# A change to a kernel

A Trainium2 kernel in raw Bass. Each change is traced through the code before it is run; then its result is given, and at the end why.

## The inputs

From the reference program:

~~~python
D_MODEL = 1024
BATCH = 1
SEQ = 256
DEPTH = 2
D_FF = 2816
DN_HEADS = 4
DN_HEAD_DIM = 128
DN_KEY_DIM = DN_HEADS * DN_HEAD_DIM
DN_VAL_DIM = DN_HEADS * DN_HEAD_DIM
DN_CONV = 4
DN_CHUNK = 64
CV_CHANNELS = 512
CV_KERNEL = 31
MLA_HEADS = 4
MLA_Q_LORA = 384
MLA_KV_LORA = 256
MLA_NOPE = 128
MLA_ROPE = 64
MLA_V = 128
ATTN_BLOCK = 128
ROPE_THETA = 10000.0
N_BRANCHES = 3
DEEPNORM_ALPHA = (2 * DEPTH) ** 0.25
DEEPNORM_BETA = (8 * DEPTH) ** -0.25
NORM_EPS = 1e-5
IN_SIZES = (DN_KEY_DIM, DN_KEY_DIM, DN_VAL_DIM, DN_VAL_DIM, DN_HEADS, DN_HEADS,
            2 * CV_CHANNELS, MLA_Q_LORA, MLA_KV_LORA, MLA_ROPE, N_BRANCHES * D_MODEL)
D_IN = sum(IN_SIZES)
N_MIXERS = 2
CONV_WIDTH = 3
ATTN_GROUPS = ((128, 1), (512, 4), (2048, 16))
N_GROUPS = len(ATTN_GROUPS)
HEADS_PER_GROUP = 5
HEAD_DIM = 64
ATTN_WIDTH = N_GROUPS * HEADS_PER_GROUP * HEAD_DIM
N_EXPERTS = 8
TOP_K = 2
D_FF_EXPERT = 2816
RMS_EPS = 1e-6
N_EVEN = (DEPTH + 1) // 2
N_ODD = DEPTH // 2
def setup_inputs(seed=0):
    out = dict(first_inputs(seed))
    for name, value in second_inputs(seed + 1).items():
        if name != "x":
            out[name + "_2"] = value
    return out
def setup_inputs(seed=0):
    import zlib
    import numpy as np
    out = dict(_drawn_inputs(seed))
    spreads = {}
    factors = {'b_gate': 8.0,
     'dn_a_log': 2.888,
     'dn_norm_w': 18.223,
     'cv_glu_b': 7.794,
     'cv_dw_b': 6.033,
     'cv_ln_g': 8.0,
     'cv_ln_b': 8.0,
     'cv_b_pw2': 4.579,
     'mla_q_norm_w': 8.0,
     'mla_kv_norm_w': 8.0}
    for name, (base, spread) in spreads.items():
        noise = np.random.default_rng([zlib.crc32(name.encode()), seed]).standard_normal(out[name].shape)
        drawn = base * np.exp(spread * noise) if base else spread * noise
        out[name] = jnp.asarray(drawn.astype(out[name].dtype))
    for name, factor in factors.items():
        out[name] = (out[name] * factor).astype(out[name].dtype)
    return out
~~~

## The kernel

This version passes the check below. Parts that the changes do not touch are left out, as marked.

~~~python
from contextlib import ExitStack
import numpy as np
import concourse.bass as bass
from concourse import mybir
F32 = mybir.dt.float32
F32R = mybir.dt.float32r
I32 = mybir.dt.int32
ALU = mybir.AluOpType
ACT = mybir.ActivationFunctionType
AX = mybir.AxisListType
P = 128
SEQ, D, DEPTH = 256, 1024, 2
TT = SEQ // P
KD = D // P
FF, FSTEP = 2816, 256
NS = FF // FSTEP
FB = FSTEP // P
# ... lines 18 to 20 left out
QL, KVL, NOPE, ROPE, VD = 384, 256, 128, 64, 128
HALF = ROPE // 2
# ... lines 23 to 27 left out
MASKED = -1e30
# ... lines 29 to 31 left out
AH, AD, AG, AJ = 15, 64, 3, 5
AW = AH * AD
A_SCALE = AD ** -0.5
DILATIONS = (1, 4, 16)
# ... lines 36 to 38 left out
MOD_COLS = 3 * D // MOD_UNITS
FFN_LAYER = 2 * NS
MIX_USES = 20
# ... lines 42 to 44 left out
TWO_PI = 2 * np.pi
ROUND = 1.5 * 2.0 ** 23
PI_A = 6.28125
PI_B = float((np.array(TWO_PI - PI_A, np.float32).view(np.int32) & np.int32(-4096)).view(np.float32))
PI_C = float(np.float32(TWO_PI - PI_A - PI_B))
PI_SAFE = 3.1415925
# ... lines 51 to 63 left out
SECOND_PANELS = (
# ... lines 65 to 71 left out
E_WIDTH, E_STEPS = 512, 6
E_LOADS = 3 * E_STEPS
E_START = (512, 0, 1024, 1536, 2048, 2560)
# ... lines 75 to 79 left out
E_SLOT = dict(g1=0, u1=1, d0=2, g2=3, u2=0, d1=1, g3=2, u3=3, d2=0, g4=1, u4=2, d3=3, g5=0, u5=4, d4=1, d5=5, g0=2, u0=3)
# ... lines 81 to 98 left out
def build(nc, a, out):
    with ExitStack() as ctx:
# ... lines 101 to 116 left out
        mod_unit = sb("mod_unit", [P, KD * MOD_COLS])
# ... lines 118 to 124 left out
        rows = sb("rows", [P, 2, P])
        pcol = sb("pcol", [P, ROWS])
        dwcol = sb("dwcol", [P, TAPS * CB])
        ident = sb("ident", [P, P])
        ones = sb("ones", [P, P])
        causal = sb("causal", [P, P])
        prefix = sb("prefix", [P, P])
        strict = sb("strict", [P, P])
        same = sb("same", [P, P])
        in_chunk = sb("in_chunk", [P, 2, P])
        level = sb("level", [P, 6, P])
        band = sb("band", [P, AG, 3, P])
        cosine = sb("cosine", [P, 2, TT, HALF])
        sine = sb("sine", [P, 2, TT, HALF])
        mod_col = sb("mod_col", [P, 2 * DEPTH * 24])
        mod_bias = sb("mod_bias", [P, P])
        misc_col = sb("misc_col", [P, 32])
# ... lines 142 to 147 left out
        small = sb("small", [P, 328])
        arena_at = nc.sbuf_base
        arena = sb("arena", [P, 21552])
# ... lines 151 to 154 left out
        banks = ctx.enter_context(nc.psum_tensor("banks", [P, 8, 512], F32))
# ... lines 156 to 167 left out
        def expert_tile(name, rest=False):
            dims = expert_shape(name)
            if name == "d5":
                return v3(mod_rest if rest else mod_sum, 1024, *dims)
            at = E_WORDS // 2 if name == "u5" else E_SLOT[name] * E_WORDS
            return v3(expert_rest if rest else expert_raw, at, *dims)
# ... lines 174 to 252 left out
        passes, first_item, end_item = mod_sum[:, 336:344], mod_sum[:, 344:352], mod_sum[:, 352:360]
# ... lines 254 to 265 left out
        inv_freq = small[:, 160:192]
# ... lines 267 to 279 left out
        const_ready, setup_done, setup_turned = sem("const_ready"), sem("setup_done"), sem("setup_turned")
        pos_ready, col_ready, angle_ready, rope_ready = sem("pos_ready"), sem("col_ready"), sem("angle_ready"), sem("rope_ready")
# ... lines 282 to 288 left out
        mod_summed, mod_col_done = sem("mod_summed"), sem("mod_col_done")
        panel_in = [sem("panel0_in"), sem("panel1_in")]
        panel_used = sem("panel_used")
# ... lines 292 to 321 left out
        diag_ready, grow_done, grow_ready, conv_ready = sem("diag_ready"), sem("grow_done"), sem("grow_ready"), sem("conv_ready")
# ... lines 323 to 331 left out
        expert_in = [gate_in, up_in, down_in, mod_in] + panel_in
        expert_used, expert_hi, expert_lo = gate_done, gate_high, gate_low
        out_ready, stored = sem("out_ready"), sem("stored")
        def expert_done(i, name, before=False):
# ... lines 336 to 338 left out
        def _(sp):
# ... lines 340 to 349 left out
            def down_load(down, n, s):
                sp.wait_ge(down_low, n + s + 1)
                blocks = slice(s * FB, (s + 1) * FB) if isinstance(s, int) else bass.ds(s * FB, FB)
                sp.dma_start(down_w[:], down[:, blocks, :]).then_inc(down_in, 16)
# ... lines 354 to 380 left out
            def panel_load(pieces, use, parity, l=None):
                sp.wait_ge(panel_used, use + 1)
# ... lines 383 to 397 left out
            def param_loads(l):
                def to(at, n, name, pat, **kw):
                    sp.dma_start(rows[at:at + n, 0, :], a[name][bass.ds(l, 1)].rearrange(pat, **kw)).then_inc(param_in, 16)
# ... lines 401 to 415 left out
            sp.dma_start(rows[0:96, 0, :], a["mod_b_2"].rearrange("i j (b p) -> (i j b) p", p=P)).then_inc(setup_row, 16)
            sp.dma_start(rows[96:128, 0, :], a["norm_g_2"].rearrange("i j (b p) -> (i j b) p", p=P)).then_inc(setup_row, 16)
            sp.dma_start(rows[0:8, 1, :], a["c_2"].rearrange("o (b p) -> (o b) p", p=P)).then_inc(setup_row, 16)
            sp.dma_start(rows[8:32, 1, :], a["conv_w_2"][0].rearrange("j (b p) -> (j b) p", p=P)).then_inc(setup_row, 16)
            pos = small[0:2 * TT, 0:P].bitcast(I32)
# ... lines 421 to 423 left out
            with sp.Fori(0, DEPTH) as l:
                n = l * FFN_LAYER
                mod = a["mod_w_2"][bass.ds(l, 1)]
# ... lines 427 to 429 left out
                ffn_loads(of_layer("ffn1_w_gate", l), of_layer("ffn1_w_up", l), of_layer("ffn1_w_down", l), n,
                          (mod[:, 0].rearrange("o (k p) n -> p (o k) n", p=P), l * 2), first_extra)
                for use, (_, pieces) in enumerate(MIXER_PANELS):
                    panel_load(pieces, l * MIX_USES + use, use % 2, l)
                    if use == 4:
                        norm_loads("ln2", l)
                ffn_loads(of_layer("ffn2_w_gate", l), of_layer("ffn2_w_up", l), of_layer("ffn2_w_down", l), n + NS,
                          (mod[:, 1].rearrange("o (k p) n -> p (o k) n", p=P), l * 2 + 1), lambda: norm_loads("ln3", l))
            for use, (name, pieces) in enumerate(SECOND_PANELS):
# ... lines 439 to 444 stand in the diff
                e = sp.value_load(plan[0:1, i:i + 1] if isinstance(i, int) else plan[0:1, bass.ds(i, 1)], min_val=0, max_val=NE - 1)
                return [a[name][0, bass.ds(e, 1)].rearrange("o (k p) n -> p (o k) n", p=P)
                        for name in ("moe_w_gate_2", "moe_w_up_2", "moe_w_down_2")]
            def expert_fetch(i, name, sources):
                s = int(name[1])
                sp.wait_ge(expert_used, E_BASE + expert_done(i, E_AFTER[name], E_ORDER.index(E_AFTER[name]) >= E_ORDER.index(name)))
                source = sources["gud".index(name[0])]
# ... lines 452 to 460 stand in the diff
                    expert_fetch(i, name, sources)
                sources = expert(i + 1)
                for name in E_ORDER[16:]:
                    expert_fetch(i, name, sources)
            sources = expert(last_item)
            for name in E_ORDER[:16]:
                expert_fetch(last_item, name, sources)
            sp.wait_ge(norm_done, (DEPTH * LN_LAYER + 1) * TT)
# ... lines 469 to 474 left out
        def _(pool):
            def keep(tile, op, pattern, base, step, fill):
# ... lines 477 to 490 stand in the diff
            for i in range(6):
                b = 1 << i
                m = P // (2 * b)
                tile = level[:, i, :].rearrange("p (m s r) -> p m s r", s=2, r=b)
                keep(tile, ALU.is_ge, [[-2 * b, m], [0, 2], [0, b]], -b, 1, 0.0)
                keep(tile, ALU.is_ge, [[2 * b, m], [0, 2], [0, b]], 2 * b - 1, -1, 0.0)
            pool.drain()
            nc.gpsimd.memset(prefix[0:CHUNK, CHUNK:], 0.0)
            pool.drain()
            nc.gpsimd.memset(strict[CHUNK:, 0:CHUNK], 0.0)
            pool.drain()
            nc.gpsimd.memset(same[0:CHUNK, CHUNK:], 0.0)
            pool.drain()
            nc.gpsimd.memset(same[CHUNK:, 0:CHUNK], 0.0)
            for half in range(2):
                pool.drain()
                nc.gpsimd.memset(in_chunk[half * CHUNK:(half + 1) * CHUNK, half, :], 1.0)
            pool.drain()
            for i in range(6):
# ... lines 510 to 522 stand in the diff
                nc.gpsimd.tensor_tensor(z, z, norm_row[:].rearrange("p (o v) -> p o v", o=1).to_broadcast([P, TT * HEADS, HD]),
                                        ALU.mult).then_inc(z_scaled, 1)
                pool.wait_ge(lower_ready, l + 1)
                for i in range(1, 6):
                    if i > 1:
# ... lines 528 to 533 stand in the diff
            return nc.tensor.transpose(out, tile, ident[0:k, 0:k])
        def split_mm(out, w, x, start, stop):
            mm(out, w[0], x[0], start=start, stop=False)
# ... lines 537 to 569 left out
        def ffn_down(pe, n, s, first=False, final=False, units=unit_parts, weights=down_parts, width=SEQ):
# ... lines 571 to 597 left out
        def expert_in_pe(pe, i, name, bank, before=False):
# ... lines 599 to 615 left out
        def expert_down_pe(pe, i, s, step):
# ... lines 617 to 619 left out
            blocks = expert_cols(s) // P
# ... lines 621 to 657 left out
                last.then_inc(scattered, 1)
            if not final:
                expert_up_pe(pe, i, 0, at + E_STEPS + 1)
# ... lines 661 to 676 stand in the diff
                for half in range(2):
                    for j in range(4):
# ... lines 679 to 684 stand in the diff
            act.wait_ge(done, n + s + 1)
            for half in halves(tile):
                act_fn(weights[0][:, half, :], tile[:, half, :], ACT.Copy).then_inc(high, 1)
        def halves(tile):
            k = tile.shape[1] // 2
            return slice(0, k), slice(k, 2 * k)
# ... lines 691 to 699 left out
        def turned_act(act, before):
            for t in range(TT):
                act.wait_ge(turned, before + 2 * t + 2)
                act_fn(x_parts[0][:, :, t * P:(t + 1) * P], turned_tile(t), ACT.Copy).then_inc(x_high, 1)
        def x_high_act(act, x=x_parts, width=SEQ):
            act.drain()
            for half in halves(HT):
                act_fn(x[0][:, half, :], HT[:, half, 0:width], ACT.Copy).then_inc(x_high, 1)
        def silu_act(act, n, s, width):
            act.wait_ge(gate_done, n + s + 2)
            act.wait_ge(unit_ready, n + s + 1)
            act_fn(ffn_tmp[:, 0:width], banks[:, 4, 0:width], ACT.Silu).then_inc(silu_done, 1)
        def ffn_act(act, n):
            def step(s, final=False):
# ... lines 714 to 721 left out
                act_fn((last_unit_parts if final else unit_parts)[0], act_t, ACT.Copy).then_inc(unit_high, 1)
# ... lines 723 to 726 left out
        def expert_high_act(act, i, name):
            loads, own = slot_loads(name)
            extra = 1 if E_SLOT[name] in (E_SLOT["g0"], E_SLOT["u0"]) else 0
            act.wait_ge(expert_in[E_SLOT[name]], E_IN[E_SLOT[name]] + (i * loads + own + extra) * 16 + 16)
            act.wait_ge(expert_used, E_BASE + expert_done(i, name) - 3)
            tile, high = expert_tile(name), expert_high(name)
            for half in halves(tile):
                act_fn(high[:, half, :], tile[:, half, :], ACT.Copy).then_inc(expert_hi, 1)
        def expert_silu_act(act, i, s, step, width):
            act.wait_ge(expert_used, E_BASE + expert_done(i, f"g{s}"))
            act.wait_ge(unit_ready, step + 1)
            act_fn(ffn_tmp[:, 0:width], banks[:, 4, 0:width], ACT.Silu).then_inc(silu_done, 1)
        def expert_unit_act(act, s, step):
            blocks = expert_cols(s) // P
            act.wait_ge(turned, E_TURNED + step + 1 - E_AT)
            act_fn(slot_unit_parts[0][:, 0:blocks, :], banks[:, 3, 0:blocks * P].rearrange("p (f c) -> p f c", f=blocks),
                   ACT.Copy).then_inc(unit_high, 1)
        def expert_act(act, i, weigh_act, gathered_act, slots_act, last=False):
# ... lines 745 to 768 left out
        def mod_act(act, m):
            act.wait_ge(mod_col_done, m + 1)
# ... lines 771 to 775 left out
        def ht_act(act, before):
            for i in range(4):
                t, half = i // 2, i % 2
                act.wait_ge(turned, before + i + 1)
                act_fn(HT[:, 4 * half:4 * half + 4, t * P:(t + 1) * P],
                       banks[:, (6, 4)[t] + half, :].rearrange("p (b c) -> p b c", b=4), ACT.Copy).then_inc(ht_ready, 1)
        tt, ts, stt = nc.vector.tensor_tensor, nc.vector.tensor_scalar, nc.vector.scalar_tensor_tensor
# ... lines 783 to 804 left out
        def x_low_vec(dve, f, x=x_parts, width=SEQ):
            for i, half in enumerate(halves(HT)):
                dve.wait_ge(x_high, f * 2 + i + 1)
                tt(x[1][:, half, :], HT[:, half, 0:width], x[0][:, half, :].bitcast(F32), ALU.subtract).then_inc(x_low, 1)
        def turned_vec(dve, f):
            for t in range(TT):
                c = slice(t * P, (t + 1) * P)
                dve.wait_ge(x_high, f * 2 + t + 1)
                tt(x_parts[1][:, :, c], turned_tile(t), x_parts[0][:, :, c].bitcast(F32), ALU.subtract).then_inc(x_low, 1)
# ... lines 814 to 817 left out
        def ffn_vec(dve, n, m=None):
            def step(s, final=False):
# ... lines 820 to 835 left out
                tt(units[1], act_t, units[0].bitcast(F32), ALU.subtract).then_inc(act_ready, 1)
# ... lines 837 to 842 left out
        def expert_low_vec(dve, i, name):
            tile, rest, high = expert_tile(name), expert_tile(name, True), expert_high(name)
            for h, half in enumerate(halves(tile)):
                dve.wait_ge(expert_hi, (E_AT + expert_done(i, name)) * 2 - 1 + h)
                last = tt(rest[:, half, :], tile[:, half, :], high[:, half, :].bitcast(F32), ALU.subtract)
            last.then_inc(expert_lo, 1)
        def expert_unit_vec(dve, i, s, step, width):
            dve.wait_ge(silu_done, step + 2)
            dve.wait_ge(expert_used, E_BASE + expert_done(i, f"u{s}"))
            tt(ffn_tmp[:, E_WIDTH:E_WIDTH + width], ffn_tmp[:, 0:width], banks[:, 5, 0:width], ALU.mult).then_inc(unit_ready, 1)
        def expert_rest_vec(dve, s, step):
            blocks = expert_cols(s) // P
            dve.wait_ge(unit_high, step + 1)
            tt(slot_unit_parts[1][:, 0:blocks, :], banks[:, 3, 0:blocks * P].rearrange("p (f c) -> p f c", f=blocks),
               slot_unit_parts[0][:, 0:blocks, :].bitcast(F32), ALU.subtract).then_inc(act_ready, 1)
        def expert_vec(dve, i, last=False):
# ... lines 859 to 879 left out
        def layer_norm(dve, m, scale, whole):
            for t in range(TT):
# ... lines 882 to 897 left out
                stt(H[:, t, :], H[:, t, :], spread[:, t, 1:2], row_b[:], ALU.mult, ALU.add).then_inc(norm_done, 1)
        def mixer_pe(pe, l):
# ... lines 900 to 910 left out
            def projection(use, first_pair):
                tile = v3(panel_ready(use), 0, KD, PANEL)
                for j in range(2):
# ... lines 914 to 917 left out
                    if j == 1:
                        pe.drain().then_inc(panel_used, 1)
# ... lines 920 to 922 left out
            turn(banks[:, 7, P:P + TAPS * CB], rows[0:TAPS * CB, 1, :]).then_inc(param_turned, 1)
# ... lines 924 to 939 left out
            pe.drain().then_inc(panel_used, 1)
# ... lines 941 to 944 left out
            pe.drain().then_inc(panel_used, 1)
# ... lines 946 to 951 left out
            pe.drain().then_inc(panel_used, 1)
# ... lines 953 to 1084 left out
            pe.drain().then_inc(panel_used, 1)
# ... lines 1086 to 1095 left out
            pe.drain().then_inc(panel_used, 1)
# ... lines 1097 to 1127 left out
            pe.drain().then_inc(panel_used, 1)
# ... lines 1129 to 1165 left out
            pe.drain().then_inc(panel_used, 1)
# ... lines 1167 to 1178 left out
            pe.drain().then_inc(panel_used, 2)
        def mixer_act(act, l):
            def copy(out, src):
                return act_fn(out, src, ACT.Copy)
            def flat(ap):
                return ap.rearrange("p a b -> p (a b)")
            def gate_pair(i):
                act.wait_ge(pair_done, l * 22 + i)
                for half in range(2):
                    b = 2 * (i - 11) + half
# ... lines 1189 to 1194 stand in the diff
            for i in range(6):
                act.wait_ge(pair_done, l * 22 + i + 1)
# ... lines 1197 to 1207 left out
            for i in range(3):
                last = act_fn(flat(conv[:, 4 * i:4 * i + 4, :]), flat(conv[:, 4 * i:4 * i + 4, :]), ACT.Silu)
            last.then_inc(qkv_silu, 1)
            act.wait_ge(z_done, l + 1)
            for t in range(TT):
                last = act_fn(z_tok[:, t, :], banks[:, t, :], ACT.Silu)
# ... lines 1214 to 1330 left out
        def mixer_vec(dve, l):
            def one(ap):
# ... lines 1333 to 1338 stand in the diff
            dve.wait_ge(pair_taken, l * 23 + 6)
            for j in range(4):
                for b in range(12):
                    w = pcol[:, ROW_CONV + 12 * j + b:ROW_CONV + 12 * j + b + 1]
                    if j == 0:
                        ts(conv[:, b, :], raw[:, b, 1:1 + SEQ], w, None, ALU.mult)
                    else:
                        stt(conv[:, b, :], raw[:, b, 1 + j:1 + j + SEQ], w, conv[:, b, :], ALU.mult, ALU.add)
# ... lines 1347 to 1369 left out
            nc.vector.tensor_reduce(tok_sum, qk_sq.rearrange("p a h c -> p (a h) c"), AX.X, ALU.add).then_inc(tok_var, 1)
# ... lines 1371 to 1390 left out
            nc.vector.tensor_copy(small[:, 16:48], banks[:, 0, 0:32]).then_inc(cum_taken, 1)
# ... lines 1392 to 1425 left out
            tt(inv8, one(ident[:]).to_broadcast([P, TT * HEADS, P]), inv8, ALU.subtract).then_inc(inv_start, 1)
# ... lines 1427 to 1438 left out
            for i in range(5):
                for t in range(TT):
# ... lines 1441 to 1445 left out
                    tt(f, f, banks[:, t, :], ALU.subtract).then_inc(step_done, 1)
# ... lines 1447 to 1467 left out
            for c in range(4):
                t, r = c // 2, slice((c % 2) * CHUNK, (c % 2 + 1) * CHUNK)
                if c:
                    dve.wait_ge(read_done, l * 3 + c)
                    tt(v_new[r, t, :, :].rearrange("p h c -> p (h c)"), u_tok[r, t, :, :].rearrange("p h c -> p (h c)"),
                       banks[r, 0, :], ALU.subtract).then_inc(v_new_ready, 1)
# ... lines 1474 to 1494 left out
            nc.vector.tensor_reduce(o_sum, sq8, AX.X, ALU.add).then_inc(o_var, 1)
# ... lines 1496 to 1512 left out
            for t in range(TT):
                q = banks[:, 3, t * SEQ:(t + 1) * SEQ].rearrange("p (h c) -> p h c", h=HEADS)
                k = lora[:, t, QL + KVL:704].rearrange("p (o c) -> p o c", o=1)
                for heads, src, dsts in ((HEADS, q, (q_rot[:, t, :, :],)), (1, k, (k_rot[:, t, 0:1, :], k_rot[:, t, 1:2, :]))):
# ... lines 1517 to 1519 left out
                    part_ = [rope_t[:, i, at:at + heads * HALF].rearrange("p (h c) -> p h c", h=heads) for i in range(4)]
# ... lines 1521 to 1542 left out
            ts(s_max, s_max, -MLA_SCALE, None, ALU.mult).then_inc(max_ready, 1)
# ... lines 1544 to 1550 left out
        NORMS = DEPTH * LN_LAYER
        FFN2 = DEPTH * FFN_LAYER
        FFNS = 2 * DEPTH + 1
        PAIRS, TAKEN = DEPTH * 22, DEPTH * 23
        @block.tensor
        def _(pe):
            for s in (gate_done, up_done, down_done):
                pe.drain().then_inc(s, 1)
            pe.drain().then_inc(panel_used, 2)
# ... lines 1560 to 1575 stand in the diff
                ffn_pe(pe, n + NS, l * 2 + 1)
                pe.wait_ge(norm_done, l * 6 + 7)
                mod_pe(pe, l * 2 + 1)
            def norm_pe(j):
                spin(5, (4, 4, 4, 4)[j])
                for t in range(TT):
                    pe.wait_ge(norm_done, 2 * (NORMS + 1 + j) + t + 1)
                    for q in range(4):
                        for half in range(2):
                            b = 2 * q + half
                            last = turn(banks[:, 4 + q, half * SEQ + t * P:half * SEQ + (t + 1) * P], x_norm[:, t, b * P:(b + 1) * P])
# ... lines 1587 to 1589 left out
                for i in range(2):
                    last = mm(banks[:, i, :], ones[:], diag[:, 4 * i:4 * i + 4, :].rearrange("p b c -> p (b c)"), start=True, stop=True)
                last.then_inc(grow_done, 1)
                pe.wait_ge(ht_ready, 4 * (DEPTH + 1 + j))
# ... lines 1594 to 1598 left out
            for use in range(6):
# ... lines 1600 to 1610 left out
                pe.drain().then_inc(panel_used, 1)
# ... lines 1612 to 1623 left out
            pe.drain().then_inc(panel_used, 2)
# ... lines 1625 to 1628 left out
            for i in range(12):
# ... lines 1630 to 1637 left out
                if t == 1:
                    pe.drain().then_inc(panel_used, 1)
# ... lines 1640 to 1694 left out
            pe.drain().then_inc(panel_used, 2)
# ... lines 1696 to 1702 left out
            for t in range(TT):
                mm(banks[:, 7, t * NE:(t + 1) * NE], prefix[:], chosen[:, t, :], start=True, stop=t == 0)
                if t:
                    mm(banks[:, 7, t * NE:(t + 1) * NE], ones[:], chosen[:, 0, :], start=False, stop=True)
            for t in range(TT):
                mm(banks[:, 7, 16:16 + NE], ones[:], chosen[:, t, :], start=t == 0, stop=t == TT - 1)
            mm(banks[:, 6, 0:P], ones[:], prefix[:], start=True, stop=True).then_inc(counted, 1)
            spin(5, 10)
# ... lines 1711 to 1718 left out
            expert_pe(pe, last_item, True)
        @block.scalar
# ... lines 1721 to 1733 stand in the diff
                turned_act(act, l * 12)
                ffn_act(act, n)
# ... lines 1736 to 1751 left out
            def norm_act(j, high=False):
                rms_act(j)
                for q in range(4):
# ... lines 1755 to 1760 left out
                    if high and q % 2:
                        half = halves(HT)[q // 2]
                        act.drain()
                        act_fn(x_parts[0][:, half, :], HT[:, half, :], ACT.Copy).then_inc(x_high, 1)
                act.wait_ge(grow_done, j + 1)
# ... lines 1766 to 1769 left out
            for i in range(8):
                act.wait_ge(pair_done, PAIRS + i + 1)
                dst = b_conv if i < 4 else c_conv
                act_fn(dst[:, 2 * (i % 4):2 * (i % 4) + 2, :], banks[:, 4 + i % 4, :].rearrange("p (a b) -> p a b", a=2), ACT.Copy).then_inc(pair_taken, 1)
            act.wait_ge(mix_done, DEPTH + 1)
# ... lines 1775 to 1778 left out
            for i in range(12):
# ... lines 1780 to 1783 left out
                act_fn(dst, banks[:, 4 + i % 4, 0:cols], ACT.Copy).then_inc(pair_taken, 1)
# ... lines 1785 to 1813 left out
            def slots_act(i):
                act.wait_ge(down_done, i + FFNS * NS + 2)
                act_fn(slot_out[:, 0:512], banks[:, 0, :], ACT.Copy)
                act.wait_ge(expert_used, E_BASE + expert_done(i, "d5"))
                act_fn(slot_out[:, 512:D], banks[:, 1, :], ACT.Copy).then_inc(slots_taken, 1)
# ... lines 1819 to 1829 stand in the diff
                expert_act(act, i, weigh_act, gathered_act, slots_act)
            expert_act(act, last_item, weigh_act, gathered_act, slots_act, True)
            rms_act(4)
        @block.vector
        def _(dve):
# ... lines 1835 to 1837 left out
            dve.drain().then_inc(norm_done, TT)
            dve.wait_ge(setup_row, 112)
# ... lines 1840 to 1877 stand in the diff
                turned_vec(dve, l * 2)
                ffn_vec(dve, n, l * 2)
# ... lines 1880 to 1886 left out
            def norm_start(j):
                tt(mod_col[:, 24 * j:24 * j + 24], mod_col[:, 24 * j:24 * j + 24], mod_bias[:, 24 * j:24 * j + 24], ALU.add)
                dve.drain()
                stt(mod_scale, mod_col[:, 24 * j + 8:24 * j + 16], 1.0, mod_bias[:, 96 + 8 * j:104 + 8 * j], ALU.add, ALU.mult)
                for b in range(KD):
                    last = ts(diag[:, b, :], ident[:], mod_col[:, 24 * j + 16 + b:24 * j + 17 + b], None, ALU.mult)
                last.then_inc(diag_ready, 1)
            def norm_vec(j):
                for t in range(TT):
# ... lines 1896 to 1898 left out
                    ts(x_norm[:, t, :], H[:, t, :], spread[:, t, 1:2], None, ALU.mult).then_inc(norm_done, 1)
            def residual(j, src, tile=None, whole=None):
# ... lines 1901 to 1903 left out
                for t in range(TT):
                    if t == 0 and tile is not None:
                        dve.wait_ge(tile_done, tile)
                    if t == 1 and whole is not None:
# ... lines 1908 to 1910 left out
                    tt(H[:, t, :], H[:, t, :], ffn_tmp[:], ALU.add)
                    dve.drain().then_inc(var_ready, 1)
# ... lines 1913 to 1918 stand in the diff
                two = slice(2 * i, 2 * i + 2)
                dve.wait_ge(pair_done, PAIRS + 8 + i + 1)
                tt(v_pad[:, two, 4:260], banks[:, 4 + i, :].rearrange("p (a b) -> p a b", a=2), c_conv[:, two, :], ALU.mult)
                for j in range(3):
                    dve.drain()
                    for b in (2 * i, 2 * i + 1):
                        w = misc_col[:, 8 + 8 * j + b:9 + 8 * j + b]
                        if j == 0:
                            ts(conv_o[:, b, :], v_pad[:, b, 2:2 + SEQ], w, None, ALU.mult)
                        else:
                            stt(conv_o[:, b, :], v_pad[:, b, 2 + j:2 + j + SEQ], w, conv_o[:, b, :], ALU.mult, ALU.add)
# ... lines 1930 to 1932 left out
            residual(0, acc, NORMS + 1, (mix_done, DEPTH + 1))
# ... lines 1934 to 1940 left out
            for t in range(TT):
# ... lines 1942 to 1954 left out
                tt(dst[:, :, HALF:], p2, p3, ALU.add).then_inc(a_rotated, 1)
            dve.wait_ge(setup_done, 1)
            for h in range(AH):
                dve.wait_ge(a_scored, h + 1)
                tt(a_s[:, h, :], banks[:, h % 8, 0:3 * P], band[:, h // AJ, :, :].rearrange("p i c -> p (i c)"), ALU.add).then_inc(a_masked, 1)
# ... lines 1960 to 2002 left out
            rank = r_rank.rearrange("p (o e) -> p o e", o=1).to_broadcast([P, TT, NE])
            def first_largest(src, top, hot):
                nc.vector.tensor_reduce(top, src, AX.X, ALU.max)
# ... lines 2006 to 2010 left out
                nc.vector.tensor_reduce(r_top, r_eq, AX.X, ALU.max)
                dve.drain()
                tt(hot, r_eq, wide(r_top, TT, NE), ALU.is_equal)
                dve.drain()
            first_largest(r_log, r_first, r_hot1)
            stt(r_rest, r_hot1, -3e38, r_log, ALU.mult, ALU.add)
            dve.drain()
            first_largest(r_rest, r_second, r_hot2)
            tt(r_exp, r_second, r_first, ALU.subtract).then_inc(route_exp, 1)
            nc.vector.memset(prefix[0:CHUNK, CHUNK:], 1.0)
# ... lines 2021 to 2026 stand in the diff
            dve.drain()
            tt(r_exp, r_exp, r_w1, ALU.mult)
# ... lines 2029 to 2032 left out
            tt(v3(small, 256, TT, NE), r_hot1, r_hot2, ALU.add)
            dve.drain()
            dve.wait_ge(counted, 1)
            nc.vector.tensor_copy(count_up, banks[:, 6, 0:P])
            nc.vector.tensor_copy(counts, banks[:, 7, 16:16 + NE])
# ... lines 2038 to 2043 stand in the diff
            dve.drain()
            nc.vector.tensor_copy(end_item, passes)
# ... lines 2046 to 2049 left out
            tt(first_item, end_item, passes, ALU.subtract)
            def by_item(ap):
                return ap.rearrange("p (i o) -> p i o", o=1).to_broadcast([P, ITEMS, NE])
            def by_expert(ap):
                return ap.rearrange("p (o e) -> p o e", o=1).to_broadcast([P, ITEMS, NE])
            def pick_expert(out_, src):
                tt(item_tmp, item_hot, by_expert(src), ALU.mult)
                dve.drain()
                nc.vector.tensor_reduce(out_, item_tmp, AX.X, ALU.add)
                dve.drain()
            tt(item_tmp, by_item(count_up[:, 0:ITEMS]), by_expert(end_item), ALU.is_gt)
# ... lines 2061 to 2071 left out
            tt(item_pass, count_up[:, 0:ITEMS], item_pass, ALU.subtract)
            dve.drain()
            ts(item_pass, item_pass, -1.0, -float(P), ALU.add, ALU.mult)
# ... lines 2075 to 2078 left out
            def weigh_vec(i):
                for t in range(TT):
                    last = ts(weigh[:, t, :], count_up, mod_sum[:, bass.ds(256 + t * ITEMS + i, 1)], mod_sum[:, bass.ds(288 + t * ITEMS + i, 1)],
                              ALU.is_equal, ALU.mult)
                last.then_inc(weigh_ready, 1)
            def pick_vec(i):
                for t in range(TT):
                    last = ts(pick[:, t, :], count_up, mod_sum[:, bass.ds(256 + t * ITEMS + i, 1)], None, ALU.is_equal)
                last.then_inc(pick_ready, 1)
# ... lines 2088 to 2096 stand in the diff
            expert_unit_vec(dve, -1, 0, E_AT, E_WIDTH)
            def sum_vec(i):
                for t in range(TT):
# ... lines 2100 to 2113 left out
            for t in range(TT):
# ... lines 2115 to 2117 left out
                stt(H[:, t, :], H[:, t, :], spread[:, t, 1:2], row_b[:], ALU.mult, ALU.mult).then_inc(out_ready, 1)
# ... lines 2119 to 2139 left out
~~~

## The check

Each version is built for the chip and then run in the instruction-level simulator with its race detector on. The run must end, and the outputs must be finite and agree with the reference within bounds. A version can fail by a data race, a semaphore race, a deadlock, NaN or inf, wrong values, a read of memory that it has not written, or a refusal by the build. The simulator fills memory that was never written with NaN and refuses most reads of bytes that still belong to an earlier tile.

## Change 1, to the kernel above

~~~diff
--- before.py
+++ after.py
@@ -439,6 +439,12 @@
                 panel_load(pieces, DEPTH * MIX_USES + use, use % 2)
                 if name == "conv_out" and use == 7:
                     ffn_loads(by_k(a["ffn_w_gate_2"][0]), by_k(a["ffn_w_up_2"][0]), by_k(a["ffn_w_down_2"][0]), DEPTH * FFN_LAYER)
+            first = [a[name][0, 0:1].rearrange("o (k p) n -> p (o k) n", p=P) for name in ("moe_w_gate_2", "moe_w_up_2")]
+            c = slice(E_START[0], E_START[0] + E_WIDTH)
+            sp.wait_ge(panel_used, 2 + DEPTH * MIX_USES + len(SECOND_PANELS))
+            sp.dma_start(expert_tile("g0"), first[0][:, :, c]).then_inc(expert_in[E_SLOT["g0"]], 16)
+            sp.wait_ge(grow_done, 4)
+            sp.dma_start(expert_tile("u0"), first[1][:, :, c]).then_inc(expert_in[E_SLOT["u0"]], 16)
             sp.wait_ge(plan_ready, 1)
             last_item = sp.value_load(plan[0:1, ITEMS:ITEMS + 1], min_val=3, max_val=ITEMS - 2)
             def expert(i):
@@ -452,9 +458,6 @@
                 c = slice(E_START[s], E_START[s] + expert_cols(s))
                 src = source[:, c.start // P:c.stop // P, :] if name[0] == "d" else source[:, :, c]
                 sp.dma_start(expert_tile(name), src).then_inc(expert_in[E_SLOT[name]], 16)
-            first = expert(0)
-            sp.dma_start(expert_tile("g0"), first[0][:, :, E_START[0]:E_START[0] + E_WIDTH]).then_inc(expert_in[E_SLOT["g0"]], 16)
-            sp.dma_start(expert_tile("u0"), first[1][:, :, E_START[0]:E_START[0] + E_WIDTH]).then_inc(expert_in[E_SLOT["u0"]], 16)
             with sp.Fori(0, last_item) as i:
                 sources = expert(i)
                 for name in E_ORDER[:16]:
@@ -477,14 +480,14 @@
                 pool.drain()
                 nc.gpsimd.affine_select(out=tile, in_=tile, pattern=pattern, compare_op=op, fill=fill, base=base,
                                         channel_multiplier=step)
-            for tile, value in ((ident, 0.0), (ones, 1.0), (causal, 0.0), (prefix, 1.0), (strict, 1.0), (same, 1.0),
-                                (in_chunk, 0.0), (level, 1.0)):
+            nc.gpsimd.memset(ident[:], 0.0)
+            keep(ident[:], ALU.not_equal, [[-1, P]], 0, 1, 1.0)
+            pool.drain().then_inc(const_ready, 1)
+            for tile, value in ((ones, 1.0), (causal, 0.0), (prefix, 1.0), (strict, 1.0), (same, 1.0), (in_chunk, 0.0), (level, 1.0)):
                 nc.gpsimd.memset(tile[:], value)
             nc.gpsimd.memset(glu_pad[:, :, 0:32], 0.0)
             for j in range(HALF):
                 nc.gpsimd.memset(small[:, 160 + j:161 + j], float(np.float32(10000.0) ** np.float32(-j / HALF)))
-            keep(ident[:], ALU.not_equal, [[-1, P]], 0, 1, 1.0)
-            pool.drain().then_inc(const_ready, 1)
             keep(causal[:], ALU.is_ge, [[-1, P]], 0, 1, MASKED)
             keep(prefix[:], ALU.is_ge, [[1, P]], 0, -1, 0.0)
             keep(strict[:], ALU.is_ge, [[-1, P]], -1, 1, 0.0)
@@ -510,13 +513,6 @@
                 b = 1 << i
                 nc.gpsimd.memset(level[:, i, :].rearrange("p (m s r) -> p m s r", s=2, r=b)[:, :, 1, :], 0.0)
             pool.drain().then_inc(const_ready, 1)
-            pool.wait_ge(angle_ready, 1)
-            nc.gpsimd.memset(band[:, 0, :, :], 0.0)
-            keep(band[:, 0, 1, :], ALU.is_ge, [[1, P]], 0, -1, MASKED)
-            for g in range(AG):
-                for i in (0, 2):
-                    keep(band[:, g, i, :], ALU.is_ge, [[-1, P]], 0, 1, MASKED)
-            pool.drain().then_inc(setup_done, 1)
             with pool.Fori(0, DEPTH) as l:
                 pool.wait_ge(z_taken, l + 1)
                 z = z_tok.rearrange("p t (h v) -> p (t h) v", h=HEADS)
@@ -528,6 +524,13 @@
                         pool.wait_ge(turn_done, l * 10 + 2 * (i - 1))
                     nc.gpsimd.tensor_tensor(part.rearrange("p t h c -> p (t h) c"), lower.rearrange("p t h c -> p (t h) c"),
                                             level[:, i:i + 1, :].to_broadcast([P, TT * HEADS, P]), ALU.mult).then_inc(part_ready, 1)
+            pool.wait_ge(angle_ready, 1)
+            nc.gpsimd.memset(band[:, 0, :, :], 0.0)
+            keep(band[:, 0, 1, :], ALU.is_ge, [[1, P]], 0, -1, MASKED)
+            for g in range(AG):
+                for i in (0, 2):
+                    keep(band[:, g, i, :], ALU.is_ge, [[-1, P]], 0, 1, MASKED)
+            pool.drain().then_inc(setup_done, 1)
         mm = nc.tensor.matmul
         def turn(out, tile):
             k = tile.shape[0]
@@ -661,16 +664,16 @@
         def spin(bank, n):
             for _ in range(n):
                 mm(banks[:, bank, :], ident[:], level[:, 0:4, :].rearrange("p i c -> p (i c)"), start=True, stop=True)
-        def mod_pe(pe, m):
+        def mod_pe(pe, m, blocks=range(24)):
             pe.wait_ge(mod_summed, m + 1)
-            for b in range(24):
+            for b in blocks:
                 last = mm(banks[:, 0, b:b + 1], mod_sum[:, b * P:(b + 1) * P], ones[:, 0:1], start=True, stop=True)
-            last.then_inc(mod_col_done, 1)
+            if blocks[-1] == 23:
+                last.then_inc(mod_col_done, 1)
         def turn_h(pe, done, mod=None, fill=0):
             for t in range(TT):
                 if t == 1 and mod is not None:
-                    spin(5, 1)
-                    mod_pe(pe, mod)
+                    mod_pe(pe, mod, range(16))
                 elif t == 1 and fill:
                     spin(5, fill)
                 pe.wait_ge(norm_done, done + t + 1)
@@ -679,6 +682,8 @@
                         b = 4 * half + j
                         last = turn(banks[:, (6, 4)[t] + half, j * P:(j + 1) * P], H[:, t, b * P:(b + 1) * P])
                     last.then_inc(turned, 1)
+            if mod is not None:
+                mod_pe(pe, mod, range(16, 24))
         act_fn = nc.scalar.activation
         def panel_high(act, n, s, landed_, done, tile, weights, high):
             act.wait_ge(landed_, (n + s) * 16 + 16)
@@ -1189,6 +1194,9 @@
                     last = act_fn(gates[:, b, :], banks[:, 4 + i % 4, half * SEQ:(half + 1) * SEQ], ACT.Sigmoid,
                                   bias=pcol[:, ROW_GATE + b:ROW_GATE + b + 1])
                 last.then_inc(pair_taken, 1)
+            act.wait_ge(rope_ready, 2 * l + 1)
+            act_fn(sine.rearrange("p s t c -> p (s t c)"), arena[:, 0:P], ACT.Sin)
+            act_fn(cosine.rearrange("p s t c -> p (s t c)"), arena[:, P:2 * P], ACT.Sin)
             act.wait_ge(param_turned, l + 1)
             copy(pcol[:, 0:ROWS], banks[:, 7, 0:ROWS])
             copy(dwcol[:, 0:TAPS * CB], banks[:, 7, P:P + TAPS * CB]).then_inc(param_ready, 1)
@@ -1333,6 +1341,28 @@
                 return ap.rearrange("p (o c) -> p o c", o=1)
             def th(ap):
                 return ap.rearrange("p (t h) -> p t h", t=TT)
+            dve.wait_ge(const_ready, 2)
+            angle, other, turns = arena[:, 0:P], arena[:, P:2 * P], arena[:, 2 * P:3 * P]
+            for i in range(2 * TT):
+                ts(angle[:, i * HALF:(i + 1) * HALF], inv_freq, small[:, 320 + i:321 + i], None, ALU.mult)
+            dve.drain()
+            ts(turns, angle, float(1 / TWO_PI), None, ALU.mult)
+            dve.drain()
+            ts(turns, turns, ROUND, None, ALU.add)
+            dve.drain()
+            ts(turns, turns, ROUND, None, ALU.subtract)
+            for part_ in (PI_A, PI_B, PI_C):
+                dve.drain()
+                stt(angle, turns, -part_, angle, ALU.mult, ALU.add)
+            dve.drain()
+            ts(other, angle, float(np.pi / 2), None, ALU.add)
+            dve.drain()
+            ts(turns, other, float(np.pi), -TWO_PI, ALU.is_gt, ALU.mult)
+            dve.drain()
+            tt(other, other, turns, ALU.add)
+            dve.drain()
+            ts(arena[:, 0:2 * P], arena[:, 0:2 * P], PI_SAFE, -PI_SAFE, ALU.min, ALU.max)
+            dve.drain().then_inc(rope_ready, 2)
             nc.vector.memset(raw[:, :, 0:4], 0.0)
             dve.drain()
             dve.wait_ge(param_ready, l + 1)
@@ -1560,16 +1590,15 @@
             pe.wait_ge(const_ready, 1)
             pe.wait_ge(setup_row, 112)
             pe.wait_ge(pos_ready, 1)
-            turn(banks[:, 0, 0:P], rows[:, 0, :])
-            turn(banks[:, 0, P:P + 32], rows[0:32, 1, :])
-            turn(banks[:, 0, 160:164], small[0:2 * TT, 192:192 + P]).then_inc(setup_turned, 1)
-            pe.wait_ge(col_ready, 1)
-            pe.wait_ge(const_ready, 2)
+            turn(banks[:, 3, 0:P], rows[:, 0, :])
+            turn(banks[:, 3, P:P + 32], rows[0:32, 1, :])
+            turn(banks[:, 3, 160:164], small[0:2 * TT, 192:192 + P]).then_inc(setup_turned, 1)
             with pe.Fori(0, DEPTH) as l:
                 n = l * FFN_LAYER
                 turn_h(pe, l * 6)
                 ffn_pe(pe, n, l * 2)
                 turn_h(pe, l * 6 + 2, l * 2)
+                pe.wait_ge(const_ready, 2)
                 mixer_pe(pe, l)
                 turn_h(pe, l * 6 + 4, fill=4)
                 spin(0, 2)
@@ -1721,13 +1750,10 @@
         def _(act):
             act.drain().then_inc(silu_done, 1)
             act.wait_ge(setup_turned, 1)
-            act_fn(mod_bias[:], banks[:, 0, 0:P], ACT.Copy)
-            act_fn(misc_col[:, 0:8], banks[:, 0, P:P + 8], ACT.Silu)
-            act_fn(misc_col[:, 8:32], banks[:, 0, P + 8:P + 32], ACT.Copy)
-            act_fn(small[:, 320:324], banks[:, 0, 160:164], ACT.Copy).then_inc(col_ready, 1)
-            act.wait_ge(angle_ready, 1)
-            act_fn(sine.rearrange("p s t c -> p (s t c)"), arena[:, 0:P], ACT.Sin)
-            act_fn(cosine.rearrange("p s t c -> p (s t c)"), arena[:, P:2 * P], ACT.Sin).then_inc(rope_ready, 1)
+            act_fn(mod_bias[:], banks[:, 3, 0:P], ACT.Copy)
+            act_fn(misc_col[:, 0:8], banks[:, 3, P:P + 8], ACT.Silu)
+            act_fn(misc_col[:, 8:32], banks[:, 3, P + 8:P + 32], ACT.Copy)
+            act_fn(small[:, 320:324], banks[:, 3, 160:164], ACT.Copy).then_inc(col_ready, 1)
             with act.Fori(0, DEPTH) as l:
                 n = l * FFN_LAYER
                 gate_act(act, n, 0)
@@ -1819,11 +1845,11 @@
             def weigh_act(i):
                 act.wait_ge(weigh_turned, i + 1)
                 act_fn(weighT.rearrange("p t c -> p (t c)"), banks[:, 2, 0:SEQ], ACT.Copy).then_inc(weigh_taken, 1)
+            expert_high_act(act, -1, "g0")
+            expert_high_act(act, -1, "u0")
             act.wait_ge(plan_ready, 1)
             last_item = act.value_load(plan[0:1, ITEMS:ITEMS + 1], min_val=3, max_val=ITEMS - 2)
             gathered_act(0)
-            expert_high_act(act, -1, "g0")
-            expert_high_act(act, -1, "u0")
             expert_high_act(act, 0, "g1")
             expert_silu_act(act, -1, 0, E_AT, E_WIDTH)
             with act.Fori(0, last_item) as i:
@@ -1840,38 +1866,6 @@
             nc.vector.tensor_copy(small[0:2 * TT, 192:192 + P], small[0:2 * TT, 0:P].bitcast(I32)).then_inc(pos_ready, 1)
             dve.wait_ge(const_ready, 1)
             dve.wait_ge(col_ready, 1)
-            angle, other, turns = arena[:, 0:P], arena[:, P:2 * P], arena[:, 2 * P:3 * P]
-            for i in range(2 * TT):
-                ts(angle[:, i * HALF:(i + 1) * HALF], inv_freq, small[:, 320 + i:321 + i], None, ALU.mult)
-            dve.drain()
-            ts(turns, angle, float(1 / TWO_PI), None, ALU.mult)
-            dve.drain()
-            ts(turns, turns, ROUND, None, ALU.add)
-            dve.drain()
-            ts(turns, turns, ROUND, None, ALU.subtract)
-            for part_ in (PI_A, PI_B, PI_C):
-                dve.drain()
-                stt(angle, turns, -part_, angle, ALU.mult, ALU.add)
-            dve.drain()
-            ts(other, angle, float(np.pi / 2), None, ALU.add)
-            dve.drain()
-            ts(turns, other, float(np.pi), -TWO_PI, ALU.is_gt, ALU.mult)
-            dve.drain()
-            tt(other, other, turns, ALU.add)
-            dve.drain()
-            ts(arena[:, 0:2 * P], arena[:, 0:2 * P], PI_SAFE, -PI_SAFE, ALU.min, ALU.max)
-            for g in (1, 2):
-                r = DILATIONS[g]
-                hot = arena[:, 3 * P + 16 * g:3 * P + 16 * g + r]
-                nc.vector.tensor_reduce(hot, ident[:].rearrange("p (m r) -> p r m", r=r), AX.X, ALU.add)
-                dve.drain()
-                ts(hot, hot, 1.0, -MASKED, ALU.subtract, ALU.mult)
-                dve.drain()
-                nc.vector.tensor_copy(band[:, g, :, :].rearrange("p i (m r) -> p (i m) r", r=r),
-                                      hot.rearrange("p (o r) -> p o r", o=1).to_broadcast([P, 3 * P // r, r]))
-            dve.drain().then_inc(angle_ready, 1)
-            dve.wait_ge(rope_ready, 1)
-            dve.wait_ge(const_ready, 2)
             with dve.Fori(0, DEPTH) as l:
                 n = l * FFN_LAYER
                 gate_vec(dve, n, 0)
@@ -1913,6 +1907,16 @@
             dve.drain().then_inc(var_ready, TT)
             norm_start(0)
             norm_vec(0)
+            for g in (1, 2):
+                r = DILATIONS[g]
+                hot = mod_unit[:, KD * P + 16 * g:KD * P + 16 * g + r]
+                nc.vector.tensor_reduce(hot, ident[:].rearrange("p (m r) -> p r m", r=r), AX.X, ALU.add)
+                dve.drain()
+                ts(hot, hot, 1.0, -MASKED, ALU.subtract, ALU.mult)
+                dve.drain()
+                nc.vector.tensor_copy(band[:, g, :, :].rearrange("p i (m r) -> p (i m) r", r=r),
+                                      hot.rearrange("p (o r) -> p o r", o=1).to_broadcast([P, 3 * P // r, r]))
+            dve.drain().then_inc(angle_ready, 1)
             nc.vector.memset(v_pad[:, :, 0:4], 0.0)
             dve.wait_ge(pair_taken, TAKEN + 8)
             for i in range(4):
@@ -2021,6 +2025,7 @@
             tt(chosen, r_hot1, r_hot2, ALU.add)
             dve.drain().then_inc(chosen_ready, 1)
             dve.wait_ge(route_exp, 2)
+            expert_low_vec(dve, -1, "g0")
             ts(r_w1, r_exp, 1.0, None, ALU.add)
             dve.drain()
             nc.vector.reciprocal(r_w1, r_w1)
@@ -2038,6 +2043,8 @@
             tt(token_rank.rearrange("p t e -> p (t e)"), banks[:, 7, 0:TT * NE], chosen.rearrange("p t e -> p (t e)"), ALU.mult)
             dve.drain()
             ts(passes, counts, 0.0, None, ALU.is_gt)
+            dve.drain()
+            nc.vector.memset(passes[:, 0:1], 1.0)
             ts(more, counts, float(P), None, ALU.is_gt)
             dve.drain()
             tt(passes, passes, more, ALU.add)
@@ -2088,9 +2095,8 @@
             dve.drain().then_inc(sum_done, 2)
             last_item = dve.value_load(plan[0:1, ITEMS:ITEMS + 1], min_val=3, max_val=ITEMS - 2)
             pick_vec(0)
+            expert_low_vec(dve, -1, "u0")
             x_low_vec(dve, FFNS, slot_x_parts, P)
-            expert_low_vec(dve, -1, "g0")
-            expert_low_vec(dve, -1, "u0")
             weigh_vec(0)
             pick_vec(1)
             expert_low_vec(dve, 0, "g1")
~~~

### Trace

1. Hunks in order.
- SP: the g0 and u0 expert loads become fixed to expert 0. They move ahead of `plan_ready`, behind `panel_used` and `grow_done` >= 4.
- SP: the old `first = expert(0)` loads go.
- Pool setup: `ident` is built first and `const_ready` reaches 1 right after. The memsets of `ones`, `causal`, `prefix`, `strict`, `same`, `in_chunk`, `level`, `glu_pad` and `small[:,160:192]` follow.
- Pool: band building moves behind the Fori.
- PE: `mod_pe` takes a block range, and `turn_h` splits it 16 + 8 and drops one `spin`.
- ACT mixer: the two Sin activations enter the loop.
- DVE mixer: the angle arithmetic enters the loop, `rope_ready` += 2.
- PE setup: bank 0 becomes bank 3, `col_ready` is no longer awaited, and `const_ready` 2 is awaited only before `mixer_pe`.
- ACT setup: bank 3, Sin removed.
- ACT tail: g0/u0 high parts before `plan_ready`.
- DVE setup: angle and band work removed together with waits on `rope_ready` and `const_ready` 2. The band work lands after `norm_vec(0)`.
- DVE routing: g0 low part earlier, `passes[:,0:1]` set to 1, u0 low part before `x_low_vec`.

2. Bank 3 in setup. PE writes columns 0 to 163 and increments `setup_turned`. ACT reads them, then increments `col_ready`. Can PE overwrite bank 3 before ACT reads it? The first `turn_h` writes banks 6, 7, 4 and 5. The split FFN weights come from ACT by `panel_high`, queued behind the four setup copies, and ACT is strict FIFO by the Trainium skill's TensorE page. FFN products that need an ACT high part follow those copies. The FFN bodies are left out, but the shown data dependencies close this.

3. Sin in the loop. DVE adds 2 per trip: `rope_ready` is 2 after l=0 and 4 after l=1. ACT waits for 1, then 3, and each threshold needs the matching trip. DVE then waits on `param_ready` l+1, which ACT increments after both Sin reads. The `raw` memset stands between, and the positions of `raw` and of other arena tiles are left out. The scalars `small[:,320:324]` are written by ACT before `col_ready`, which DVE awaits in setup. `inv_freq` is written by Pool after `const_ready` 1, and the new `dve.wait_ge(const_ready, 2)` covers it.

4. Could that wait form a cycle? Pool reaches `const_ready` 2 without waiting for another engine. It enters the Fori, waits for `z_taken`, and touches `angle_ready` only afterwards. DVE increments `angle_ready` after `norm_vec(0)`, and `setup_done` is awaited later, before the `band` addition. There is no cycle here.

5. Band. DVE fills groups 1 and 2 before `angle_ready`. Pool fills group 0 after it and selects on all three, then drains. The scratch is `mod_unit` columns 1040 to 1059, whose neighbours in time are left out. The readers of `band` are behind `setup_done`.

6. Constants, by reader. The new Pool order is:
`nc.gpsimd.memset(ident[:], 0.0)`, `keep(ident...)`, `pool.drain().then_inc(const_ready, 1)`, and then `for tile, value in ((ones, 1.0), ...`.
So value 1 covers `ident` alone. Formerly it came after every memset, and PE also waited for 2 before its loop. Now PE waits for 1, and 2 comes after `turn_h(pe, l * 6 + 2, l * 2)`.

7. Which PE instructions run between those waits at l=0? `turn_h(pe, 0)` uses `ident` and `H`. Its `mod` is None and its `fill` is 0, so there is no spin. Next comes `ffn_pe`, whose body is left out. Then `turn_h(pe, 2, 0)` at t=1 calls `mod_pe(pe, 0, range(16))`, which issues `mm(banks[:, 0, b:b + 1], mod_sum[:, b * P:(b + 1) * P], ones[:, 0:1], ...)`. The dropped `spin(5, 1)` would have read `level`, and that read is gone. The read of `ones` remains, in all 24 blocks.

8. Is the Pool memset of `ones` ordered before that read by some other path? `mod_pe` waits on `mod_summed` >= 1, from DVE. DVE's shown setup waits are `setup_row`, `const_ready` 1 and `col_ready`; its wait for 2 was removed and reappears in `mixer_vec`, after the layer norm. ACT waits on `setup_turned`, produced by PE after `const_ready` 1. SP's loads have no shown Pool dependency. Pool's next shown increment after 1 is the one to 2, and nobody in this stretch awaits 2. So neither direct nor transitive order joins the memset of `ones` to the matmul.

9. Could elapsed time serve? A whole FFN lies between, so `ones` will almost certainly hold 1.0 and the numbers stay right. Elapsed time is not an order, however: the Trainium skill's overview says that engines run in parallel and that unsynchronised access to one memory is a hazard. A race detector has reason to report this pair. At l=1 the pair is ordered, since PE has passed `const_ready` 2.

10. The same early release exposes the `glu_pad` memset, formerly before value 1. Whether it shares bytes with FFN storage is left out, so nothing is concluded.

11. `mod_pe` split: blocks 0 to 15 have `blocks[-1]` 15 and give no increment; 16 to 23 give the single `mod_col_done`. The second call's wait is already met. Calls with the default range still end at 23. Counts hold.

12. Expert 0. `passes[:,0:1]` is 1 even for a count of zero. Above 128 tokens `more` adds 1. DVE drains between the comparison and the memset, and again before the addition. Item 0 is therefore expert 0, matching the fixed loads; with no tokens its selections are empty. The g0 load gets slot 2's semaphore and u0 slot 3's, as before. The high parts precede the low parts, with g0 before u0 on both engines. Slot storage lifetimes are left out.

13. Weighing: semaphore counts, rope, band and the forced item show no certain fault. The unordered pair of Pool's `ones` memset and PE's first `mod_pe` exists on every schedule in the printed lines and comes early, at l=0. Values would probably be correct. The forecast is a data race reported on `ones`.

Verdict before the run: it fails with a data race (chance of passing: 14 in 100).

### Result

The version failed with a data race.

~~~text
RaceCondition: Single-core race (core 0)
READ(ones) without proper synchronization with prior op WRITE(ones) which is Pool instruction #8, but this READ is only synchronized with Pool instructions through #7.
Prior Instruction I-862 :  PL Memset out=[dt.float32@ones_set:[[128, 128], [1, 128]]] mode=Const constant=1065353216 
Current Instruction I-1617 :  PE Matmult wait:S[mod_summed]>=R[PE_tmp_1614] out=[dt.float32@banks_set:[[4096, 128], [1, 1]]] in=[dt.float32@ones_set:[[128, 128], [1, 1]], dt.float32@mod_sum_set:[[3072, 128], [1, 128]]] start_tensor_calc=True stop_tensor_calc=True tile_size=(128, 128) tile_position=(0, 0) 
~~~

## Trying a fix

Steps 6 to 8 found this. The message's Pool Memset I-862 fills `ones` with 1.0 after `const_ready` 1; PE's I-1617, waiting on `mod_summed`, reads it in `mod_pe`. The memset must precede the drain carrying value 1; no other printed early reader needs mending.

~~~diff
--- before.py
+++ after.py
@@ -482,7 +482,8 @@
                                         channel_multiplier=step)
             nc.gpsimd.memset(ident[:], 0.0)
+            nc.gpsimd.memset(ones[:], 1.0)
             keep(ident[:], ALU.not_equal, [[-1, P]], 0, 1, 1.0)
             pool.drain().then_inc(const_ready, 1)
-            for tile, value in ((ones, 1.0), (causal, 0.0), (prefix, 1.0), (strict, 1.0), (same, 1.0), (in_chunk, 0.0), (level, 1.0)):
+            for tile, value in ((causal, 0.0), (prefix, 1.0), (strict, 1.0), (same, 1.0), (in_chunk, 0.0), (level, 1.0)):
                 nc.gpsimd.memset(tile[:], value)
             nc.gpsimd.memset(glu_pad[:, :, 0:32], 0.0)
~~~

Pool finishes `ones` before the drain that raises `const_ready` to 1, which PE awaits ahead of every matmul. `ones` is written once and no semaphore count changes, so the patch itself adds little risk. The run stopped early, at the first `mod_pe`, so a hidden fault may remain: the bytes of `glu_pad`, the angle scratch in `arena`, or the early expert loads. Those layouts are left out; passing is still the likelier outcome. Chance of passing: 77 in 100.

The patched version passed the check.

The run confirms that the reported race is gone and that no other fault shows in the simulator; the patched version was not run on a chip. The patch cures the fault, since the `ones` fill now precedes the drain behind value 1. It gives up a little: `const_ready` 1 again waits for that fill. The try's "must precede" is too strong: a PE wait for 2 ahead of the split `turn_h` would also order the pair, with more order than it needs.

## Why change 1 failed

The deciding rule comes from the Trainium skill's architecture page: engines run in parallel and are ordered only through semaphores, so a semaphore value covers only the writes that precede its increment. Before the change, value 1 was released after the `ones` memset, and PE awaited 2 before its loop as well. The order is missing on the chip too, but a whole FFN, its body left out here, stands between the accesses; whether a chip would read a wrong value is unclear and was not run.

The trace in hindsight. The verdict before the run was right, and steps 6 to 8 reached the reported pair by its real cause.

Step 5 is false in "`mod_unit` columns 1040 to 1059": KD * P = 1024, so g=1 with r=4 takes 1040 to 1043 and g=2 with r=16 takes 1056 to 1071.

Step 6 is false in "Formerly it came after every memset": the partial memsets of `prefix`, `strict`, `same` and `in_chunk`, the six later memsets of `level` and the one of `band` already followed value 1. The `ones` memset did precede it.

The result confirms step 8, which relied on an omitted FFN body. Steps 2, 3, 5, 10 and 12 left storage or FFN details open; the patched version's simulator pass reports no fault there, which settles nothing about the chip.

To carry over. When a semaphore increment moves ahead of some initial writes and a consumer's later wait is also delayed, list every tile read between the two waits, helper calls included, and check which increment covers its write.
